# Raw-semaphore ordering of the vector multiplies in a packed GELU-gate kernel

A Trainium2 kernel in Tile, reviewed for correctness before it was run.

## The reference

~~~python
import numpy as np
from scipy.special import erf
def setup_inputs():
    batch, seq, dim = (32, 512, 2048)
    return {'x': np.random.randn(batch, seq, dim).astype(np.float32)}
def reference(x: np.ndarray) -> np.ndarray:
    half_dim = x.shape[-1] // 2
    x1, x2 = (x[..., :half_dim].copy(), x[..., half_dim:].copy())
    gelu_x1 = 0.5 * x1 * (1 + erf(x1 / np.sqrt(2)))
    return (gelu_x1 * x2).astype(np.float32)
import numpy as _np_drawn
_drawn = setup_inputs
def setup_inputs():
    _np_drawn.random.seed(182683824)
    return _drawn()
~~~

## The kernel before

This version failed with a data race:

~~~text
RaceCondition: Single-core race (core 0)
WRITE(a0_tile) without proper synchronization with prior op READ(a0_tile) which is DVE instruction #1, but this WRITE is only synchronized with DVE instructions through #0.
Prior Instruction I-90 : DVE TensorTensor wait:S[gelu_done]>=1 out=[dt.float32@a0_tile_set:[[16384, 128], [1, 5120]]] in=[dt.float32@a0_tile_set:[[16384, 128], [2048, 5], [1, 1024]], dt.float32@a0_tile_set+1024:[[16384, 128], [2048, 5], [1, 1024]]] op=AluOpType.mult  update:S[mul_done]++1
Current Instruction I-93 : DVE TensorTensor wait:S[gelu_done]>=2 out=[dt.float32@a0_tile_set+5120:[[16384, 128], [1, 3072]]] in=[dt.float32@a0_tile_set+10240:[[16384, 128], [2048, 3], [1, 1024]], dt.float32@a0_tile_set+11264:[[16384, 128], [2048, 3], [1, 1024]]] op=AluOpType.mult  update:S[mul_done]++1
~~~

~~~python
from contextlib import ExitStack
import concourse.bass as bass
import concourse.tile as tile
from concourse import bass_utils, mybir
from concourse._compat import with_exitstack
GELU = mybir.ActivationFunctionType.Gelu
@with_exitstack
def kernel_body(
    ctx: ExitStack,
    tc: tile.TileContext,
    x: bass.AP,
    out: bass.AP,
):
    nc = tc.nc
    P = nc.NUM_PARTITIONS
    x_flat = x.flatten_outer_dims()
    out_flat = out.flatten_outer_dims()
    n_rows, dim = x_flat.shape
    half = dim // 2
    R = 8
    G = 32
    J = P // G
    x_t = x_flat.rearrange("(n j g h r) d -> n h g j r d", j=J, g=G, h=2, r=R)
    o_t = out_flat.rearrange("(n j g r) d -> n g j r d", j=J, g=G, r=2 * R)
    n_blocks = o_t.shape[0]
    front = [nc.alloc_sbuf_tensor(f"a{k}_tile", [P, R * dim], x.dtype) for k in range(2)]
    back = nc.alloc_sbuf_tensor("b_tile", [P, R * dim], x.dtype)
    scrap = nc.alloc_sbuf_tensor("scrap_tile", [8, 128], x.dtype)
    front_moved = [nc.alloc_semaphore(f"front_moved{k}") for k in range(2)]
    back_loaded = nc.alloc_semaphore("back_loaded")
    gelu_done = nc.alloc_semaphore("gelu_done")
    mul_done = nc.alloc_semaphore("mul_done")
    tail_stored = nc.alloc_semaphore("tail_stored")
    opened = nc.alloc_semaphore("opened")
    n = {
        sem.name: 0
        for sem in [*front_moved, back_loaded, gelu_done, mul_done, tail_stored, opened]
    }
    def counted(ins, sem, by):
        ins.then_inc(sem, by)
        n[sem.name] += by
        return ins
    def load(b, h):
        buf, sem = (front[b % 2], front_moved[b % 2]) if h == 0 else (back, back_loaded)
        return counted(nc.sync.dma_start(out=buf[:, :], in_=x_t[b, h]), sem, 16)
    def store(queue, b, lo, hi, sem):
        queue.wait_ge(mul_done, n[mul_done.name])
        counted(
            queue.dma_start(
                out=o_t[b, :, :, lo:hi, :], in_=front[b % 2][:, lo * half : hi * half]
            ),
            sem,
            16,
        )
    def compute(b, h, lo, hi):
        buf = front[b % 2] if h == 0 else back
        rows = buf[:, :].rearrange("p (r d) -> p r d", d=dim)[:, lo:hi, :]
        gelu = rows[:, :, :half]
        counted(nc.scalar.activation(out=gelu, in_=gelu, func=GELU), gelu_done, 1)
        nc.vector.wait_ge(gelu_done, n[gelu_done.name])
        packed = front[b % 2][:, (h * R + lo) * half : (h * R + hi) * half]
        counted(
            nc.vector.tensor_mul(
                out=packed.rearrange("p (r d) -> p r d", d=half),
                in0=gelu,
                in1=rows[:, :, half:],
            ),
            mul_done,
            1,
        )
    opening = nc.scalar.dma_start(out=scrap[:, :], in_=x_t[0, 0, :8, 0, 0, :128])
    counted(opening, opened, 16)
    for ins in (opening, load(0, 0), load(0, 1), load(1, 0)):
        tc.no_tile_sem_insts.add(ins.ins.name)
    tc.close()
    tc.compile()
    for b in range(n_blocks):
        k = b % 2
        last = b == n_blocks - 1
        loaded = 16 + 32 * (b // 2)
        nc.scalar.wait_ge(front_moved[k], loaded)
        for lo, hi in ((0, 5), (5, 8)):
            compute(b, 0, lo, hi)
        if last:
            store(nc.sync, b, 0, R, tail_stored)
        nc.scalar.wait_ge(back_loaded, 16 * (b + 1))
        if last:
            for lo, hi in ((0, 2), (2, 4), (4, 8)):
                compute(b, 1, lo, hi)
                if hi % 4 == 0:
                    store(nc.sync, b, R + hi - 4, R + hi, tail_stored)
        else:
            for lo, hi in ((0, 5), (5, 8)):
                compute(b, 1, lo, hi)
            nc.sync.wait_ge(mul_done, n[mul_done.name])
            load(b + 1, 1)
            store(nc.scalar, b, 0, 2 * R, front_moved[k])
            if b + 2 < n_blocks:
                nc.sync.wait_ge(front_moved[k], n[front_moved[k].name])
                load(b + 2, 0)
    nc.scalar.wait_ge(opened, 16)
    nc.scalar.drain()
    for sem in (*front_moved, back_loaded, opened):
        nc.scalar.sem_clear(sem)
    nc.vector.drain()
    nc.vector.sem_clear(gelu_done)
    nc.sync.sem_clear(mul_done)
    nc.sync.wait_ge(tail_stored, n[tail_stored.name]).then_inc(
        tail_stored, -n[tail_stored.name]
    )
_INS = ['x']
_OUTS = [((32, 512, 1024), 'float32')]
def kernel(**inputs):
    import numpy as _np
    import concourse.bacc as _bacc
    import concourse.tile as _tile
    from concourse import mybir as _mybir
    from concourse.bass_utils import run_bass_kernel_spmd as _run
    nc = _bacc.Bacc("TRN2", target_bir_lowering=False, num_devices=1)
    arrays, args = {}, []
    for name in _INS:
        a = _np.ascontiguousarray(inputs[name])
        if a.dtype.kind in "iu":
            a = a.astype(_np.int64)
        arrays[f"in_{name}_dram"] = a
        args.append(nc.dram_tensor(f"in_{name}_dram", a.shape, _mybir.dt.from_np(a.dtype), kind="ExternalInput").ap())
    for i, (shape, dtype) in enumerate(_OUTS):
        dt = _mybir.dt.from_np(_np.dtype(dtype))
        args.append(nc.dram_tensor(f"out_{i}_dram", shape, dt, kind="ExternalOutput").ap())
    with _tile.TileContext(nc) as tc:
        kernel_body(tc, *args)
    r = _run(nc, [arrays], core_ids=[0])
    got = tuple(r.results[0][f"out_{i}_dram"] for i in range(len(_OUTS)))
    return got[0]
~~~

## The change

The kernel computes `gelu(x1) * x2` over eight blocks. ScalarE applies GELU in place, and VectorE packs the products of both half-blocks into the front buffer, so that one large DMA stores each block but the last. The change makes VectorE wait on its own `mul_done` count before every multiply but the first. A packed write then cannot start while an earlier multiply is still reading the rows it overwrites.

~~~diff
--- before.py
+++ after.py
@@ -56,8 +56,10 @@
         buf = front[b % 2] if h == 0 else back
         rows = buf[:, :].rearrange("p (r d) -> p r d", d=dim)[:, lo:hi, :]
         gelu = rows[:, :, :half]
         counted(nc.scalar.activation(out=gelu, in_=gelu, func=GELU), gelu_done, 1)
+        if n[mul_done.name]:
+            nc.vector.wait_ge(mul_done, n[mul_done.name])
         nc.vector.wait_ge(gelu_done, n[gelu_done.name])
         packed = front[b % 2][:, (h * R + lo) * half : (h * R + hi) * half]
         counted(
             nc.vector.tensor_mul(
~~~

## The check

The check is the build for the chip, then a run in the instruction-level simulator with its race detector on. The run must end, and the outputs must be finite and agree with the reference within bounds. The ways it can end:

A. it passes
B. a data race: two accesses to the same memory (SBUF, PSUM or DRAM) that nothing orders, a PSUM bank conflict among them
C. a semaphore race: a wait that different increments can meet, or an increment or clear that is not ordered with a wait and can change what the wait sees
D. deadlock or hang: instructions wait on each other for ever, whether the build finds the cycle, the simulator stops, or the run times out
E. NaN or inf turns up in an output or on the way
F. wrong values: finite, but they differ from the reference by more than the check allows
G. a read of memory that was never written or still holds another tile's data, or an access out of bounds
H. the build refuses the kernel: no space, an operand or instruction that the hardware rules do not allow, or a check of the builder such as low-precision accumulation
I. the chip stops the program with an error

## The review, before the run

**The reported race.** The first multiply of a block reads front columns 0:10240. The second writes 5120:8192, and the half-1 multiplies write 8192:16384. `nc.vector.wait_ge(mul_done, n[mul_done.name])` now requires every earlier multiply to be complete. Only VectorE increments `mul_done`, and each wait asks for a count already issued, so the wait cannot block itself. The guard skips only the first multiply. This race is closed within a block and across blocks.

**Overlap inside one multiply.** The output goes to `r*1024+d`, and the inputs come from `r*2048+d` and `r*2048+1024+d`. The write position never passes an unread input. Safe.

**ScalarE against VectorE.** Each multiply waits for the full `gelu_done` count. The activation of rows 5:8 starts at column 10240, clear of the first multiply's output 0:5120. Columns 8192:13312, written by half 1, were activated earlier and that activation has been waited for. Safe.

**Reload of `back`.** `nc.sync.wait_ge(mul_done, n[mul_done.name])` covers all four multiplies of the block, and through them the activations. ScalarE waits for `16 * (b + 1)`. Safe.

**Reload of `front`.** ScalarE waits on `mul_done` before the store. Sync waits for the store's count before `load(b + 2, 0)`. For k=0 the counts are load 16, store 32, load 48, and so on to load(6) at 112. For k=1 they end with load(7) at 112. The formula `16 + 32 * (b // 2)` agrees. Safe inside the loop.

**Last block.** The three tail stores read 0:8192, 8192:12288 and 12288:16384, each after its multiplies. Later multiplies write other columns. `tail_stored` reaches 48 and is waited for at 48. Safe.

**Deadlock.** Three loads are issued up front. Each later load depends only on work of an earlier block. None found.

**Space, layout, numerics.** The three buffers take 64 KiB per partition each, 192 KiB plus scrap, which fits. Input and output views use the same (g, j) partition order and `h*8+r` rows. GELU is the exact function in fp32. The earlier version already built and ran past its first multiply.

**Semaphore clears.** By the end `gelu_done` and `mul_done` both stand at 33.
- VectorE waited for `gelu_done` 33 before clearing it.
- Sync waited for `mul_done` 33 before clearing it. The last new VectorE wait, for 32, precedes increment 33, so the added waits are ordered before the clear.
- `back_loaded` was waited for at 128, its final value.
- `opened` is waited for explicitly at 16.
- `front_moved[1]` ends at 112, and ScalarE waited for 112.

**The place that deserves the least trust: `front_moved[0]`.** At b=6, `store(nc.scalar, b, 0, 2 * R, front_moved[k])` raises its target from 112 to 128. The only wait for a store's count sits under `if b + 2 < n_blocks`, which is 8 < 8 and therefore false. Block 7 uses `front_moved[1]` and `tail_stored`. No line waits for 128.

ScalarE then runs `nc.scalar.drain()` and `nc.scalar.sem_clear(sem)` on this semaphore. This drain waits for the engine, not for DMAs it issued. The Trainium skill's "DMA: Bandwidth & Descriptors" page says that only the full completion count shows the data has landed, and that DMAs are not ordered by sharing a queue or engine. The tail stores' count therefore says nothing about this one.

The store moves 8 MiB and is issued right after the equally large `load(7, 1)`. After that load lands, ScalarE has only about 7 µs of activations left before the clear. The 16 increments can therefore arrive on either side of the clear. The final store of block 6 is also never confirmed. Outputs would probably still be correct in simulation, so the open question is whether the detector treats this unordered increment and clear as an error.

Chances: A 37%, B 5%, C 50%, D 3%, E 0.5%, F 1.5%, G 1%, H 1.5%, I 0.5%.

Forecast: C

## The result

The version failed with a semaphore race.

~~~text
SemaphoreRace: Activation (I-282) clears semaphore 100:front_moved0 from 128 to 0 but is not ordered after these increments of it, which may then land after it:
  Activation (I-251) (incremented it to 128)
~~~

## The repair

A later version passed the same check. Against the failing version:

~~~diff
--- before.py
+++ after.py
@@ -96,7 +96,7 @@
                 compute(b, 1, lo, hi)
             nc.sync.wait_ge(mul_done, n[mul_done.name])
             load(b + 1, 1)
-            store(nc.scalar, b, 0, 2 * R, front_moved[k])
+            store(nc.scalar, b, 0, 2 * R, front_moved[k] if b + 2 < n_blocks else tail_stored)
             if b + 2 < n_blocks:
                 nc.sync.wait_ge(front_moved[k], n[front_moved[k].name])
                 load(b + 2, 0)
~~~

## Why

**The fault.** Each store of blocks 0 to 6 is issued by `store(nc.scalar, b, 0, 2 * R, front_moved[k])`, so its completion adds 16 to the same semaphore that counts the loads of that front buffer. The only wait that asks for the count such a store reaches is `nc.sync.wait_ge(front_moved[k], n[front_moved[k].name])`, and it sits under `if b + 2 < n_blocks:`. It is there to protect the buffer for the next load, not to close the semaphore.

There are 16384 rows and 2048 rows per block, so `n_blocks` is 8. The count of `front_moved0` runs as follows:

| Block | after its load | after its store |
|---|---|---|
| 0 | 16 | 32 |
| 2 | 48 | 64 |
| 4 | 80 | 96 |
| 6 | 112 | 128 |

ScalarE waits for 112 at block 6, because `loaded = 16 + 32 * (b // 2)` gives 16 + 96. That covers every earlier increment. The store of block 6 then raises the target to 128. For b=6 the condition reads 8 < 8, so Sync does not wait. Block 7 uses `front_moved1` and `tail_stored`. No line waits for 128.

At the end ScalarE runs `nc.scalar.drain()` and then `nc.scalar.sem_clear(sem)`. ScalarE issued both the store and the clear, but the increment comes from the DMA's completion, not from ScalarE's program order, and the drain does not order it. The tool says the same: the clear "from 128 to 0" is "not ordered after these increments of it", and it lists one, "Activation (I-251) (incremented it to 128)". That only one is listed fits the wait for 112.

`front_moved1` is not reported. Its last increment is the load of block 7, which takes it to 112, and ScalarE waits for 112 in block 7.

**The repair.** The changed argument, `front_moved[k] if b + 2 < n_blocks else tail_stored`, differs only for b=6. `front_moved0` then ends at 112, which ScalarE has waited for before the clear. `tail_stored` receives 16 from block 6 and 48 from the three stores of block 7, 64 in all. The closing `nc.sync.wait_ge(tail_stored, n[tail_stored.name])` takes the Python count, so it waits for 64 without being edited, and the decrement follows by the same amount. Stores from two queues share the semaphore, but its only wait is for the full sum.

This is a cure. The increment moves to a semaphore whose final value is awaited before the reset, and the store of block 6 is now confirmed before the kernel ends. A wait for 128 on ScalarE before the clear should also order the two (not run).

**Lines that have nothing to do with it.** The added `nc.vector.wait_ge(mul_done, n[mul_done.name])` deals with the earlier data race and stays in the passing version. The tail and the store line were the same in the version before, whose run stopped first at the data race.

**Not settled.** No run shows whether the outputs of the failing version were correct, nor whether the increments really landed after the clear in simulated time. The tool says that they "may"; its "from 128 to 0" would fit increments that had already landed, or a value counted at issue.

## On a chip

It could do harm: increments landing after the clear would leave `front_moved0` above zero, so if the kernel ran again with that value kept, its first wait for 16 could pass before the load had landed, and no line of the kernel confirms that block 6's store has finished when the kernel ends. This rests on the code and on the Trainium skill's "DMA: Bandwidth & Descriptors" page, by which only the full completion count shows that a DMA's data has landed. No chip run is shown.

## The review in hindsight

The review named the fault and chose the right letter. The deciding step was to write down the final value of each semaphore and look for a wait that reaches it: "No line waits for 128." It found this by evaluating the guard at the last even block, "8 < 8 and therefore false", and by not accepting the drain as an ordering of DMA increments.

It also closed the area that the change touched first, showing that the new waits on `mul_done` cannot block themselves and remain ordered before the clear. It then went on to the epilogue, which the change does not touch.

The doubt it left, "whether the detector treats this unordered increment and clear as an error", could not be settled from the code, and the odds of 37% for A and 50% for C reflect that. The count itself was not in doubt, and the tool's 128 confirms it.

## What to carry to other kernels

For every semaphore that is cleared at the end, compute its final value and find the wait that reaches that value and is ordered before the clear. Look hardest at the last one or two trips, where a guard such as `if b + 2 < n_blocks` removes the wait together with the load it served. A drain on ScalarE, the issuing engine here, does not stand in for that wait when the increment comes from a DMA. When a change cures one reported race, read the code after it too, since the checker may have stopped before reaching an older fault.
